# A change to a kernel

A Trainium2 kernel in raw Bass. Each change is traced through the code before it is run; then its result is given, and at the end why.

## The inputs

From the reference program:

~~~python
D_MODEL = 1024
BATCH = 1
SEQ = 512
DEPTH = 1
GROUP_HEADS = 4
HEAD_DIM = 64
GROUP_WIDTH = GROUP_HEADS * HEAD_DIM
N_GROUPS = 4
D_MIX = N_GROUPS * GROUP_WIDTH
IN_SIZES = (GROUP_WIDTH, GROUP_WIDTH, GROUP_WIDTH, GROUP_WIDTH, GROUP_HEADS, GROUP_HEADS, GROUP_WIDTH, GROUP_WIDTH, GROUP_WIDTH, GROUP_WIDTH, GROUP_WIDTH, GROUP_WIDTH, GROUP_WIDTH, GROUP_WIDTH, GROUP_WIDTH, GROUP_WIDTH)
N_IN = sum(IN_SIZES)
MLSTM_F_OFFSET = 4 * GROUP_WIDTH + GROUP_HEADS
MLSTM_CHUNK = 64
HGRN_CHUNK = 64
SCONV_WIDTH = 3
MOBA_BLOCK = 256
MOBA_TOPK = 3
MOBA_QCHUNK = 32
REL_BUCKETS = 32
REL_MAX_DIST = 128
N_MEM = 256
CROSS_HEADS = 4
CROSS_HEAD_DIM = 128
CROSS_WIDTH = CROSS_HEADS * CROSS_HEAD_DIM
D_FF = 2816
FFN_CONV_WIDTH = 3
RMS_EPS = 1e-6
NEG_BIG = -1e30
DEPTH_2 = 2
A_Q_HEADS = 8
A_KV_HEADS = 2
A_GROUP = A_Q_HEADS // A_KV_HEADS
A_WINDOW = 128
A_BLOCK = 128
B_HEADS = 8
GRID_W = 64
NA_KH = 8
NA_KW = 16
RET_HEADS = 8
RET_DK = D_MODEL // RET_HEADS
RET_CHUNK = 128
def setup_inputs(seed=0):
    out = dict(first_inputs(seed))
    for name, value in second_inputs(seed + 1).items():
        if name != "x":
            out[name + "_2"] = value
    return out
def setup_inputs(seed=0):
    import zlib
    import numpy as np
    out = dict(_drawn_inputs(seed))
    spreads = {}
    factors = {'mlstm_norm': 3.037,
     'hgrn_norm': 2.92,
     'ffn_conv_b': 8.0,
     'attn_norm_e_2': 8.0,
     'q_norm_a_2': 8.0,
     'k_norm_a_2': 8.0,
     'sink_a_2': 6.083,
     'q_norm_b_2': 8.0,
     'k_norm_b_2': 8.0,
     'rpb_b_2': 8.0,
     'ret_norm_o_2': 4.645,
     'ret_gn_o_2': 8.0,
     'mlp_norm_2': 3.254}
    for name, (base, spread) in spreads.items():
        noise = np.random.default_rng([zlib.crc32(name.encode()), seed]).standard_normal(out[name].shape)
        drawn = base * np.exp(spread * noise) if base else spread * noise
        out[name] = jnp.asarray(drawn.astype(out[name].dtype))
    for name, factor in factors.items():
        out[name] = (out[name] * factor).astype(out[name].dtype)
    return out
~~~

## The kernel

This version passes the check below. Parts that the changes do not touch are left out, as marked.

~~~python
from contextlib import ExitStack
import numpy as np
import concourse.bass as bass
from concourse import mybir
F32 = mybir.dt.float32
F32R = mybir.dt.float32r
U32 = mybir.dt.uint32
ALU = mybir.AluOpType
ACT = mybir.ActivationFunctionType
AX_X = mybir.AxisListType.X
AX_XY = mybir.AxisListType.XY
P = 128
D = 1024
KT = D // P
N = 512
# ... lines 16 to 64 left out
RING = 4
# ... lines 66 to 87 left out
for _name, _w in (("ident", P), ("ones", P), ("col", 16), ("stat", NSTAT + P), ("pair", 8 * P), ("row", 4 * P),
# ... lines 89 to 91 left out
CONSTS = _c
EARLY_CONSTS = CCOL["stat"]
def _constants():
# ... lines 95 to 98 left out
    at("ident", P)[:] = np.eye(P)
# ... lines 100 to 129 left out
def build(nc, x_in, mem_in, w_in, par_in, con_in, moba_in, alibi_in, na_in, dist_in, out):
    with ExitStack() as ctx:
        def sb(name, shape, dt=F32):
            return ctx.enter_context(nc.sbuf_tensor(name, shape, dt))
        def sem(name):
            return ctx.enter_context(nc.semaphore(name))
# ... lines 136 to 138 left out
        out_ps = ctx.enter_context(nc.psum_tensor("out_ps", [P, 2, N], F32))
        x = sb("x", [P, KT, N])
        xh = sb("xh", [P, KT, N], F32R)
# ... lines 142 to 145 left out
        wh = sb("wh", [P, RING, KT * P], F32R)
# ... lines 147 to 156 left out
        con = sb("con", [P, CONSTS])
# ... lines 158 to 164 left out
        def c_(name, w, p0=0, p1=P):
            return con[p0:p1, CCOL[name]:CCOL[name] + w]
        ident = c_("ident", P)
# ... lines 168 to 189 left out
        limit_ps = (turn_ps[:, 0, :], turn_ps[:, 1, :], turn_ps[:, 0, :], out_ps[:, 1, :])
# ... lines 191 to 303 left out
        block_ready = sem("block_ready")
        high_made = sem("high_made")
# ... lines 306 to 376 left out
        def _(sp):
# ... lines 378 to 380 left out
            for k in range(1, RING):
                sp.dma_start(raw[:, k, :], w_in[k * P:(k + 1) * P, :]).then_inc(unit_in[k], 16)
                if k == 1:
                    sp.dma_start(con[:, 0:EARLY_CONSTS], con_in[:, 0:EARLY_CONSTS]).then_inc(early_constants_in, 16)
            sp.dma_start(con[:, EARLY_CONSTS:], con_in[:, EARLY_CONSTS:]).then_inc(constants_in, 16)
# ... lines 386 to 393 left out
        def _(pool):
            def lower(k, high):
                pool.wait_ge(high_split, high)
                for half in (slice(0, KT * P // 2), slice(KT * P // 2, KT * P)):
                    m = pool.tensor_tensor(wl[:, k, half], raw[:, k, half], wh[:, k, half].bitcast(F32), ALU.subtract)
# ... lines 399 to 410 left out
        def _(pe):
# ... lines 412 to 418 left out
            def products(n, nkt, h, l, width, fresh=None, summing=False, start=0, summed=0, bank=None, after=None):
                o = gemm_ps[:, n % 2 if bank is None else bank, 0:width]
                for kt in range(start, nkt):
# ... lines 422 to 424 left out
                    pe.matmul(o, wh[:, n % RING, w], h[:, kt, 0:width], start=(kt == 0), stop=False)
                    pe.matmul(o, wh[:, n % RING, w], l[:, kt, 0:width], start=False, stop=False)
# ... lines 427 to 439 left out
            def begun(n, first, end, h, l, o=None):
# ... lines 441 to 444 left out
                for kt in range(first, end):
                    pe.wait_ge(rhs_ready, blocks_split[0] + kt + 1)
                    w = slice(kt * P, (kt + 1) * P)
                    pe.matmul(o, wh[:, n % RING, w], h[:, kt, :], start=(kt == 0), stop=False)
                    pe.matmul(o, wh[:, n % RING, w], l[:, kt, :], start=False, stop=False)
                    pe.matmul(o, wl[:, n % RING, w], h[:, kt, :], start=False, stop=False)
            def piece(n, o, first, end, h, l):
                for kt in range(first, end):
                    w = slice(kt * P, (kt + 1) * P)
                    pe.matmul(o, wh[:, n % RING, w], h[:, kt, :], start=(kt == 0), stop=False)
                    pe.matmul(o, wh[:, n % RING, w], l[:, kt, :], start=False, stop=False)
# ... lines 456 to 458 left out
            def units(n0, count, h, l, nkt=KT, width=N, fresh=False, summing=False, summed=0, after=None):
                if fresh:
                    pe.wait_ge(unit_split, n0 + 1)
                    if n0 >= 2:
                        pe.wait_ge(emptied, n0 - 1)
                    products(n0, nkt, h, l, width, blocks_split[0], summing, summed=summed, after=after)
                    blocks_split[0] += nkt
                    n0, count = n0 + 1, count - 1
                first = n0
                while first < min(2, n0 + count):
                    unit(first, h, l, nkt, width)
                    first += 1
                rounds = (n0 + count - first) // RING
                if rounds:
                    with pe.Fori(0, rounds) as i:
                        for n in range(first, first + RING):
                            pe.wait_ge(unit_split, RING * i + (n + 1))
                            pe.wait_ge(emptied, RING * i + (n - 1))
                            products(n, nkt, h, l, width)
                for n in range(first + RING * rounds, n0 + count):
                    unit(n, h, l, nkt, width)
            def head_stat(b, squares, bank):
                take(square_ready)
                w = CCOL["stat"] + NSTAT
                for c in range(T):
                    a = b * HEAD_COLS + 2 * c
                    m = pe.matmul(bank[:, a:a + 2], squares[:, c * P:(c + 1) * P], con[:, w:w + 2], start=True, stop=True)
                m.then_inc(square_used, 1)
            def head_spread(b, inverse, bank):
                for c in range(T):
                    for s in range(2):
                        a = b * HEAD_COLS + 2 * c + s
                        m = pe.matmul(bank[s * HD:(s + 1) * HD, c * P:(c + 1) * P],
                                      inverse[:, a:a + 1].broadcast_to([P, HD]), ident, start=True, stop=True)
                m.then_inc(spread_ready, 1)
            def early_units(n0, h, l):
                pe.wait_ge(unit_split, n0 + 2)
                pe.wait_ge(emptied, n0)
                for kt in range(KT):
                    pe.wait_ge(rhs_ready, blocks_split[0] + kt + 1)
                    if kt == KT - 1:
                        column_sum(kt)
                    piece(n0, early_bank(n0, n0), kt, kt + 1, h, l)
                    if kt < KT - 1:
                        column_sum(kt)
                        if kt >= 3:
                            piece(n0 + 1, early_bank(n0, n0 + 1), kt - 3, kt - 2, h, l)
                blocks_split[0] += KT
                piece(n0 + 1, early_bank(n0, n0 + 1), KT - 4, KT, h, l)
                for n in (n0 + 2, n0 + 3):
                    pe.wait_ge(unit_split, n + 1)
                    piece(n, early_bank(n0, n), 0, KT, h, l)
            def next_unit(n, h, l):
                pe.wait_ge(unit_split, n + 1)
                pe.wait_ge(emptied, n - 3)
                piece(n, gemm_ps[:, n % 2, :], 0, KT, h, l)
            def column_sum(b, width=N, bank=0):
                take(square_ready)
                pe.matmul(turn_ps[:, bank, 0:width], ones, sq[:, b % 2, 0:width], start=(b == 0),
                          stop=(b == KT - 1)).then_inc(square_used, 1)
            def whole_sum():
                take(square_added, KT - 1)
                token_sums(square_sum, True, True).then_inc(square_used, 2)
            def normed_unit(n, h, l):
                pe.wait_ge(unit_split, n + 1)
                pe.wait_ge(emptied, n - 1)
                piece(n, gemm_ps[:, n % 2, :], 0, 2, h, l)
                spread_tokens()
                piece(n, gemm_ps[:, n % 2, :], 2, KT, h, l)
            def token_sums(squares, first, last):
                for c in range(T):
                    col = CCOL["col"] + 4 - c
                    m = pe.matmul(turn_ps[:, 0, 0:T], squares[:, c * P:(c + 1) * P], con[:, col:col + T],
                                  start=(first and c == 0), stop=(last and c == T - 1), skip_group_check=True)
                return m
            def token_norm(apart=1):
                take(square_added, KT - 1 - apart)
                token_sums(square_sum, True, False)
                if apart == 2:
                    take(square_made, KT - 1)
                    token_sums(sq[:, (KT - 2) % 2, :], False, False)
# ... lines 540 to 545 stand in the diff
                    m = pe.transpose(spread_rstd[:, c * P:(c + 1) * P], token_rstd[:, c:c + 1].broadcast_to([P, P]),
                                     ident)
                m.then_inc(rstd_spread, 1)
            def turn_values(blocks):
                for i, a in enumerate(blocks):
                    if i >= 2:
                        take(copied_v)
                    for t in range(a.shape[1] // P):
                        m = pe.transpose(turn_ps[:, i % 2, t * P:(t + 1) * P], a[:, t * P:(t + 1) * P], ident)
                    m.then_inc(turned_v, 1)
                take(copied_v, min(2, len(blocks)))
            def turn_memory_values():
                for b in range(4):
                    for c in range(2):
                        a = (b % 2) * M + c * P
                        m = pe.transpose(out_ps[:, b // 2, a:a + P], cross_vf[:, b, c * P:(c + 1) * P], ident)
                    if b % 2:
                        m.then_inc(turned_v, 1)
            def crossed(i, first, end):
                n = FIRST["co"]
                o = (score_ps, gemm_ps)[i][:, n % 2, :]
                for kt in range(first, end):
                    w = slice((4 * i + kt) * P, (4 * i + kt + 1) * P)
                    pe.matmul(o, wh[:, n % RING, w], cross_h[:, kt, :], start=(kt == 0), stop=False)
                    pe.matmul(o, wh[:, n % RING, w], cross_l[:, kt, :], start=False, stop=False)
                    m = pe.matmul(o, wl[:, n % RING, w], cross_h[:, kt, :], start=False, stop=(kt == 3))
                return m
            def cross_attention(items):
                groups0 = taken.get(group_used, 0)
                cq, co = FIRST["cross_q"], FIRST["co"]
                def scores(i, it):
                    if i >= 2:
                        take(exp_ready)
                    if it["first"]:
                        pe.wait_ge(emptied, cq + it["group"] + 1)
                    for s in range(2):
                        m = pe.matmul(score_ps[:, i % 2, s * M:(s + 1) * M], it["q"][s], it["k"], start=True, stop=True)
                    m.then_inc(scores_ready, 1)
                def turned(i, it):
                    take(probs_ready)
                    for s in range(2):
                        for c in range(2):
                            m = pe.transpose(turn_ps[:, i % 2, (2 * c + s) * P:(2 * c + s + 1) * P],
                                             y[:, i % 3, s * M + c * P:s * M + (c + 1) * P], ident)
                    m.then_inc(probs_turned, 1)
                def values(i, it):
                    take(probs_copied)
                    if it["first"] and it["group"] >= 2:
                        pe.wait_ge(group_used, groups0 + it["group"] - 1)
                    for c in range(2):
                        m = pe.matmul(out_ps[:, it["group"] % 2, it["out"]], it["v"][c],
                                      y[:, 3 + i % 2, c * M:(c + 1) * M], start=(c == 0), stop=(c == 1))
                    m.then_inc(item_done, 1)
                n = len(items)
                for i in range(n + 3):
                    if i < n:
                        scores(i, items[i])
                    if i >= 3:
                        values(i - 3, items[i - 3])
                    if 2 <= i < n + 2:
                        turned(i - 2, items[i - 2])
                    if i in QUERY_UNITS:
                        unit(cq + QUERY_UNITS[i], xh, xl)
                    if i == n:
                        pe.wait_ge(unit_split, co + 1)
                        pe.wait_ge(emptied, co - 1)
                        pe.wait_ge(group_used, groups0 + 1)
                        crossed(1, 0, 1)
                    if i == n + 1:
                        pe.wait_ge(group_used, groups0 + 2)
                        crossed(1, 1, 2)
                take(exp_ready, 2)
                crossed(0, 0, 2)
                pe.wait_ge(group_used, groups0 + 3)
                crossed(0, 2, 3)
                crossed(1, 2, 3)
                pe.wait_ge(group_used, groups0 + 4)
                crossed(0, 3, 4)
                crossed(1, 3, 4).then_inc(unit_done, 1)
                taken[group_used] = groups0 + 4
            def pair_attention(items, between=lambda i: None, wide=False):
# ... lines 627 to 634 left out
                def turned(i, it):
                    take(probs_ready)
                    for s in range(2):
                        a = pair_probs(i, s, it["nk"], wide)
                        for c in range(it["nk"] // P):
                            t = slice(c * P, (c + 1) * P)
                            m = pe.transpose(turn_ps[:, s, t], a[:, t], ident)
                    m.then_inc(probs_turned, 1)
                def values(i, it):
# ... lines 644 to 646 left out
                    for c in range(chunks):
                        for s in range(2):
                            o = out_ps[s * HD:(s + 1) * HD, it["group"] % 2, it["tile"] * P:(it["tile"] + 1) * P]
# ... lines 650 to 665 left out
            def weighted(h, w, j, **flags):
                return pe.matmul(out_ps[(h % 2) * HD:(h % 2 + 1) * HD, h // 2, j * P:N],
                                 values1[:, j, h * HD:(h + 1) * HD], w[:, j * N + j * P:(j + 1) * N], **flags)
            filled = [0]
            def fill(count=1):
                for _ in range(count):
                    unit(later_unit(filled[0]), xh, xl)
                    filled[0] += 1
            def turn_attended(b):
                for t in range(T):
                    m = pe.transpose(turn_ps[:, 0, t * P:(t + 1) * P], proj1[:, A_V + b, t * P:(t + 1) * P], ident)
                m.then_inc(turned_v, 1)
            def limits(h):
                pe.matmul(limit_ps[h], con[:, CCOL["row"] + h * P:CCOL["row"] + (h + 1) * P],
                          gate_a, start=True, stop=True).then_inc(bound_ready, 1)
            def mlstm():
# ... lines 682 to 689 left out
                def outputs(k):
                    p, j = divmod(k, T)
                    take(weights_ready)
                    for s in range(2):
                        pe.matmul(out_ps[s * HD:(s + 1) * HD, p, j * P:N],
                                  values1[:, j, (2 * p + s) * HD:(2 * p + s + 1) * HD], gated_scores(2 * p + s, j),
                                  start=(j == 0), stop=(j == T - 1))
                    for s in range(2):
                        h = 2 * p + s
                        m = pe.matmul(turn_ps[32 * s:32 * s + 4, 1, j * P:N],
                                      con[:, CCOL["col"] + 4 - h:CCOL["col"] + 8 - h], gated_scores(h, j),
# ... lines 701 to 705 left out
                for i in range(2):
                    for t in range(T):
                        m = pe.transpose(gemm_ps[:, i, t * P:(t + 1) * P], proj1[:, M_V + i, t * P:(t + 1) * P], ident)
# ... lines 709 to 724 left out
            def spread_one(b, rows):
                w = CCOL["pair"] + b * P
                pe.matmul(gemm_ps[:, b % 2, :], con[:, w:w + P], rows, start=True, stop=True).then_inc(spread_ready, 1)
# ... lines 728 to 764 left out
            def mix_rows(u, first, end):
# ... lines 766 to 768 left out
                for k in range(first, end):
# ... lines 770 to 776 left out
                    pe.matmul(o, wh[:, n % RING, w], xh[:, kt, :], start=(k == 0), stop=False)
                    pe.matmul(o, wh[:, n % RING, w], xl[:, kt, :], start=False, stop=False)
# ... lines 779 to 781 left out
            def hgrn():
                pe.wait_ge(bias_added, 4)
                for i in range(2):
                    for t in range(T):
                        m = pe.transpose(turn_ps[:, i, t * P:(t + 1) * P], proj1[:, H_I + i, t * P:(t + 1) * P], ident)
# ... lines 787 to 790 left out
                for t in range(T):
                    m = pe.transpose(score_ps[:, 0, 4 * t:4 * t + 4], gate_b[0:4, t * P:(t + 1) * P], ident[0:4, 0:4])
# ... lines 793 to 804 left out
                for b in range(2):
                    if b == 0:
                        take(level_ready)
                        far(0, turn_ps)
                        far(1, out_ps)
# ... lines 810 to 843 left out
            def retention(h, s):
# ... lines 845 to 850 left out
                def values(j):
                    take(weights_ready)
                    for c in range(2):
                        for i, (vp, wp) in enumerate(((0, 0), (0, 1), (1, 0))):
                            m = pe.matmul(out_ps[:, c, :], values_hl[vp][:, j, c * P:(c + 1) * P], ret_w[wp][:, j, :],
# ... lines 856 to 858 left out
                if s == 0:
# ... lines 860 to 864 left out
                    for i, a in enumerate((v0, v1)):
                        for t in range(T):
                            m = pe.transpose(turn_ps[:, i, t * P:(t + 1) * P], a[:, t * P:(t + 1) * P], ident)
# ... lines 868 to 882 left out
                        values(j)
                elif s == 4:
                    take(square_added)
                    if h in TOKEN_HEADS:
                        token_sums(sq[:, 0, :], True, True).then_inc(square_used, 1)
                    else:
                        pe.matmul(turn_ps[:, 0, :], ones, sq[:, 0, :], start=True, stop=True).then_inc(square_used, 1)
                    take(square_made, 2)
                elif h in TOKEN_HEADS:
                    spread_tokens()
            def high_products(n, o):
                pe.wait_ge(high_split, n + 1)
                for kt in range(KT):
                    if n == 0:
                        pe.wait_ge(rhs_ready, kt + 1)
                    w = slice(kt * P, (kt + 1) * P)
                    pe.matmul(o, wh[:, n % RING, w], xh[:, kt, :], start=(kt == 0), stop=False)
                    pe.matmul(o, wh[:, n % RING, w], xl[:, kt, :], start=False, stop=False)
            def low_products(n, o):
                pe.wait_ge(unit_split, n + 1)
                for kt in range(KT):
                    m = pe.matmul(o, wl[:, n % RING, kt * P:(kt + 1) * P], xh[:, kt, :], start=False, stop=(kt == KT - 1))
                m.then_inc(unit_done, 1)
            for n in range(4):
                high_products(n, first_bank(n))
                if n == 1:
                    pe.wait_ge(early_constants_in, 16)
                    take(square_added, KT - 2)
                    token_sums(square_sum, True, False)
                    take(square_made, KT)
                    token_sums(sq[:, (KT - 1) % 2, :], False, True).then_inc(square_used, 2)
                low_products(n, first_bank(n))
                if n == 1:
                    spread_tokens()
            blocks_split[0] += KT
            for n in (4, 5, 6):
                pe.wait_ge(unit_split, n + 1)
                pe.wait_ge(emptied, n - 3 if n < 6 else n - 1)
                piece(n, first_bank(n), 0, KT, xh, xl)
            hgrn()
            mlstm()
            pair_attention(pair_items("moba"), finish_mixers, wide=True)
            take(spread_used, 2)
            def memory_sum(b):
                take(square_ready)
                pe.matmul(turn_ps[:, 1, 0:M], ones, mem_sq[:, b % 2, :], start=(b == 0),
                          stop=(b == KT - 1)).then_inc(square_used, 1)
            mix = FIRST["mix"]
            for u in range(KT):
                if u < 2:
                    mix_rows(u, 4, KT)
                else:
                    unit(mix + u, xh, xl)
                if u == 1:
                    blocks_split[0] += 6
                if u < 4:
                    memory_sum(2 * u)
                    memory_sum(2 * u + 1)
            token_norm()
            for u in range(8):
                unit(FIRST["memory"] + u, mem_h, mem_l, width=M)
                if u >= 2:
                    column_sum(u - 2)
            units(FIRST["cross_q"], 1, xh, xl, fresh=True, summing=True, summed=KT - 2)
            pe.wait_ge(emptied, FIRST["memory"] + 8)
            turn_memory_values()
            unit(FIRST["cross_q"] + 1, xh, xl)
            take(copied_v, 2)
            cross_attention(cross_items())
            for n in range(FIRST["co"] + 1, FIRST["co"] + U_CO):
                pe.wait_ge(unit_split, n + 1)
                pe.wait_ge(emptied, n - 1)
                for i, o in enumerate((score_ps[:, n % 2, :], gemm_ps[:, n % 2, :])):
                    for kt in range(4):
                        w = slice((4 * i + kt) * P, (4 * i + kt + 1) * P)
                        pe.matmul(o, wh[:, n % RING, w], cross_h[:, kt, :], start=(kt == 0), stop=False)
                        pe.matmul(o, wh[:, n % RING, w], cross_l[:, kt, :], start=False, stop=False)
                        last = pe.matmul(o, wl[:, n % RING, w], cross_h[:, kt, :], start=False, stop=(kt == 3))
                    if i == 0 and n == FIRST["co"] + U_CO - 1:
                        last.then_inc(half_crossed, 1)
# ... lines 963 to 968 stand in the diff
            units(fup0 + 6, 2 * FF1_PARTS[0] - 6, xh, xl)
            for p in (1, 2):
                units(FIRST[f"fup{p}"], 2 * FF1_PARTS[p], xh, xl)
                units(FIRST[f"fdown{p - 1}"], KT, *hidden[(p - 1) % 2], nkt=FF1_PARTS[p - 1], fresh=True)
            units(FIRST["fdown2"], KT, *hidden[0], nkt=FF1_PARTS[2], fresh=True)
            token_norm()
            even, even_out = FIRST["even_in"], FIRST["even_out"]
            def query_stat(b):
# ... lines 977 to 982 stand in the diff
            query_stat(1)
            query_stat(2)
            next_unit(even + 5, xh, xl)
            query_stat(3)
            query_stat(4)
            unit(even + 6, xh, xl)
            take(rows_ready)
            query_spread(4, score_ps[:, 0, :])
            query_spread(0, score_ps[:, 1, :])
            for t in range(T):
                m = pe.transpose(turn_ps[:, 0, t * P:(t + 1) * P], proj2[:, E_AV, t * P:(t + 1) * P], ident)
            m.then_inc(turned_v, 1)
            pe.wait_ge(unit_split, even + 8)
            pe.wait_ge(emptied, even + 6)
            piece(even + 7, gemm_ps[:, 0, :], 0, 4, xh, xl)
            take(spread_used)
            query_spread(1, score_ps[:, 0, :])
            take(spread_used)
            query_spread(2, score_ps[:, 1, :])
            piece(even + 7, gemm_ps[:, 0, :], 4, KT, xh, xl)
            take(spread_used, 2)
            def neighbour_stat(b):
                head_stat(b, y[:, 7 + b % 2, :], gemm_ps[:, 0, :])
            def neighbour_spread(b):
                head_spread(b, neighbour_std, gemm_ps[:, 0, :])
            def turn_neighbour(k):
                pe.wait_ge(emptied, even + 15 + k)
                for t in range(T):
                    m = pe.transpose(gemm_ps[:, 1, t * P:(t + 1) * P], proj2[:, E_BV + k, t * P:(t + 1) * P], ident)
                m.then_inc(turned_v, 1)
            def prepare_neighbour(i):
                if i == 1:
                    take(copied_v)
                    take(spread_used)
                if 1 <= i <= 8:
                    neighbour_stat(i - 1)
                if i in WINDOW_PIECES:
                    u, first, end = WINDOW_PIECES[i]
                    if first == 0:
                        pe.wait_ge(unit_split, even + u + 1)
                        pe.wait_ge(emptied, even + (7 if u == 8 else u))
                        if u > 14:
                            take(copied_v)
                    piece(even + u, gemm_ps[:, 1, :], first, end, xh, xl)
                if i == 0:
                    pe.wait_ge(emptied, even + 8)
                    query_spread(3, gemm_ps[:, 0, :])
                if i in WINDOW_TURNS:
                    turn_neighbour(WINDOW_TURNS[i])
                if i == 10:
                    take(rows_ready)
                if 10 < i <= 18:
                    take(spread_used)
                if 10 <= i <= 17:
                    neighbour_spread(SPREAD_ORDER[i - 10])
            pair_attention(pair_items("window"), prepare_neighbour)
            outputs0 = taken[group_used]
            def window_part(i):
                if i in LAST_PIECES:
                    piece(even + 17, gemm_ps[:, 1, :], *LAST_PIECES[i], xh, xl)
                if i == 3:
                    turn_neighbour(3)
                for u, first, end in OUT_PIECES.get(i, []):
                    if first == 0:
                        pe.wait_ge(unit_split, even_out + u + 1)
                        if u == 0:
                            take(copied_v)
                        if i == 17:
                            pe.wait_ge(scores_used, taken[scores_used] + 1)
                    if end <= 4:
                        pe.wait_ge(rhs_ready, blocks_split[0] + end)
                    else:
                        pe.wait_ge(group_used, outputs0 + end - 4)
                    piece(even_out + u, out_banks[u], first, end, xh, xl)
            pair_attention(pair_items("neighbour"), window_part)
            blocks_split[0] += 4
            pe.wait_ge(group_used, outputs0 + 4)
            for u in range(4):
                piece(even_out + u, out_banks[u], 7 if u < 2 else 4, KT, xh, xl)
            for u in range(4, KT):
# ... lines 1063 to 1124 left out
        def _(act):
# ... lines 1126 to 1137 left out
            def raise_to(n):
                while raised[0] <= min(n, UNITS - 1):
# ... lines 1140 to 1143 left out
                    act.activation(wh[:, k % RING, :], raw[:, k % RING, :], ACT.Copy).then_inc(high_split, 1)
# ... lines 1145 to 1183 left out
            def added_to(n0, count):
                def ready(b):
                    take(block_ready)
                    if b < count:
# ... lines 1188 to 1195 left out
            def cross_attention(items):
# ... lines 1197 to 1209 left out
                def outputs(i, it):
                    act.wait_ge(item_done, items0 + i + 1)
                    act.activation(cross_h[:, it["group"], :], out_ps[:, it["group"] % 2, :],
# ... lines 1213 to 1224 left out
            def pair_attention(items, whole=False, between=lambda i: None, wide=False):
# ... lines 1226 to 1243 left out
                def outputs(i, it):
                    act.wait_ge(item_done, items0 + i + 1)
                    if whole:
                        act.activation(y[:, 5 + it["group"], :], out_ps[:, it["group"] % 2, :],
                                       ACT.Identity).then_inc(high_ready, 1)
                        return
                    o, a = xh[:, it["to"], :], out_ps[:, it["group"] % 2, :]
# ... lines 1251 to 1271 left out
            def fill(count=1):
                for _ in range(count):
# ... lines 1274 to 1295 left out
            def mlstm():
# ... lines 1297 to 1308 left out
                for b in range(2):
                    m = act.activation(mixed_m[:, b, :], out_ps[:, b, :], ACT.Identity)
# ... lines 1311 to 1336 left out
            def hgrn():
# ... lines 1338 to 1378 left out
                for b in range(2):
# ... lines 1380 to 1385 left out
                    for s in range(2):
                        take(far_ready)
                        w, ps = weights[s], turn_ps if b or not s else out_ps
# ... lines 1389 to 1404 left out
                for b in range(2):
                    m = act.activation(mixed[:, b, :], out_ps[:, b, :], ACT.Identity)
# ... lines 1407 to 1414 left out
            def retention(h, s):
# ... lines 1416 to 1426 left out
                elif s == 3:
# ... lines 1428 to 1431 left out
                    for c in range(2):
                        act.activation(sq[:, c, :], out_ps[:, c, :], ACT.Square).then_inc(square_made, 1)
# ... lines 1434 to 1514 left out
            for b in range(2):
                take(turned_v)
                act.activation(cross_v[:, :, b * M:(b + 1) * M].rearrange("p t (b c) -> p t b c", c=P),
                               out_ps[:, b, :].rearrange("p (b t c) -> p t b c", t=2, c=P),
# ... lines 1519 to 1533 left out
            raise_to(FIRST["fup0"] + 3)
# ... lines 1535 to 1543 left out
            even, even_out = FIRST["even_in"], FIRST["even_out"]
            raise_to(even + 3)
            for b in range(5):
                act.wait_ge(emptied, even + b + 1)
# ... lines 1548 to 1550 left out
                raise_to(even + 4 + b)
# ... lines 1552 to 1556 left out
            raise_to(even + 9)
            copy_values([values_a])
            raise_to(even + 10)
            def copy_neighbour(k):
                copy_values([values_b[:, :, k * P:(k + 1) * P]], gemm_ps[:, 1:2, :])
            def prepare_neighbour(i):
                if i in WINDOW_TURNS:
                    copy_neighbour(WINDOW_TURNS[i])
                if i < 8:
                    act.wait_ge(emptied, even + 6 + i + 1)
# ... lines 1567 to 1573 left out
                if i in WINDOW_RAISES:
                    raise_to(even + WINDOW_RAISES[i])
# ... lines 1576 to 1630 left out
        def _(dve):
# ... lines 1632 to 1679 left out
            def fill(count=1):
                for _ in range(count):
# ... lines 1682 to 1722 left out
            def cross_attention(items):
# ... lines 1724 to 1738 left out
                def outputs(it):
                    take(high_ready)
                    b = it["group"]
                    done(dve.tensor_tensor(cross_l[:, b, :], out_ps[:, b % 2, :], cross_h[:, b, :].bitcast(F32),
# ... lines 1743 to 1755 left out
            def pair_attention(items, between=lambda i: None, whole=False, wide=False):
# ... lines 1757 to 1781 left out
                def outputs(it):
# ... lines 1783 to 1786 left out
                    h, l, a = xh[:, it["to"], :], xl[:, it["to"], :], out_ps[:, it["group"] % 2, :]
# ... lines 1788 to 1852 left out
            def hgrn():
# ... lines 1854 to 1913 left out
                for b in range(2):
                    if not b:
                        fill(FILL_START)
                    def scores(lev):
                        mask = con[:, CCOL["level"] + lev * P:CCOL["level"] + (lev + 1) * P].bitcast(U32)
# ... lines 1919 to 1949 left out
            def retention(h, s):
# ... lines 1951 to 1968 left out
                elif s == 3:
# ... lines 1970 to 1974 left out
                    for c in range(2):
                        stt(tmp[:, c, :], out_ps[:, c, :], p_("gn", 2 * h + c), head_in[h % 2][:, 4 + c, :],
# ... lines 1977 to 2020 left out
            def gated():
# ... lines 2022 to 2024 left out
                for p in range(len(FF1_PARTS)):
                    for i in range(FF1_PARTS[p]):
                        n, t, u = FIRST[f"fup{p}"] + 2 * i, tmp[:, b % 2, :], padded[b % 2]
                        scaled(n, u[:, 2:N + 2], ps=early_bank(FIRST["fup0"], n))
# ... lines 2029 to 2031 left out
                        done(dve.tensor_tensor(t, sq[:, b % 2, :], early_bank(FIRST["fup0"], n + 1), ALU.mult), emptied)
# ... lines 2033 to 2138 left out
            even, even_out = FIRST["even_in"], FIRST["even_out"]
            def project(u, bank=None):
                if u < 6:
                    scaled(even + u, proj2[:, u, :], ps=early_bank(even, even + u))
                else:
                    scaled(even + u, proj2[:, u, :].rearrange("p (c r) -> p r c", r=8), bank=bank,
# ... lines 2145 to 2344 left out
~~~

## The check

Each version is built for the chip and then run in the instruction-level simulator with its race detector on. The run must end, and the outputs must be finite and agree with the reference within bounds. A version can fail by a data race, a semaphore race, a deadlock, NaN or inf, wrong values, a read of memory that it has not written, or a refusal by the build. The simulator fills memory that was never written with NaN and refuses most reads of bytes that still belong to an earlier tile.

## Change 1, to the kernel above

~~~diff
--- before.py
+++ after.py
@@ -540,6 +540,9 @@
                 take(square_made, 1 if apart == 2 else KT)
                 token_sums(sq[:, (KT - 1) % 2, :], False, True).then_inc(square_used, 2)
                 spread_tokens()
+            def keep_clock(count, n):
+                for i in range(count):
+                    pe.matmul(out_ps[:, i % 2, :], wh[:, (n - 1) % RING, 0:P], xh[:, 0, :], start=True, stop=True)
             def spread_tokens():
                 take(token_rstd_ready)
                 for c in range(T):
@@ -963,6 +966,7 @@
                 last.then_inc(unit_done, 1)
             token_norm(apart=2)
             fup0 = FIRST["fup0"]
+            keep_clock(13, fup0)
             early_units(fup0, xh, xl)
             for n in (fup0 + 4, fup0 + 5):
                 next_unit(n, xh, xl)
@@ -977,6 +981,7 @@
                 head_stat(b, sq[:, b % 2, :], turn_ps[:, 0, :])
             def query_spread(b, bank):
                 head_spread(b, query_std, bank)
+            keep_clock(13, even)
             early_units(even, xh, xl)
             query_stat(0)
             next_unit(even + 4, xh, xl)
~~~

### Trace

1. The hunks.
- Hunk 1 defines `keep_clock(count, n)`: `count` matmuls into `out_ps[:, i % 2, :]`, stationary `wh[:, (n - 1) % RING, 0:P]`, moving `xh[:, 0, :]`, `start=True, stop=True`. It has no wait and no increment.
- Hunk 2 calls `keep_clock(13, fup0)` between `token_norm(apart=2)` and `early_units(fup0, xh, xl)`.
- Hunk 3 calls `keep_clock(13, even)` after `token_norm()` and before `early_units(even, xh, xl)`.

2. Legality. `wh` is `[P, RING, KT * P]` F32R, so `0:P` gives 128x128. `xh` is `[P, KT, N]` F32R, so the moving operand is 128x512. The output is 512 fp32, or 2048 bytes, which is one PSUM bank. Both operands have the types and the memory used by `piece`. This closes: no refusal follows from the operands.

3. Trips. i=0 writes `out_ps` bank 0, i=1 bank 1, i=6 bank 0, i=12 bank 0: seven writes to bank 0 and six to bank 1. All are on one PE queue, and the Trainium skill's tensor engine page says matmuls start and complete in program order. Each has `start=True`, so none depends on an earlier sum. No increment is added, so no semaphore count shifts.

4. Does anything else still use `out_ps` at the first call? The cross attention's outputs are read by ACT and DVE. Its PE part ends with `pe.wait_ge(group_used, groups0 + 4)`, and the later co units write `score_ps` and `gemm_ps`. The cross readers are therefore closed by that wait. The definitions of `spread_rstd` and `early_bank` are left out, so a clash of those with `out_ps` is neither shown nor excluded.

5. Who writes `xh[:, 0, :]`, and when? `token_norm` ends in `spread_tokens()`, which takes `token_rstd_ready`, transposes into `spread_rstd` and gives `rstd_spread`. The next PE code is `early_units`, which for kt=0 does `pe.wait_ge(rhs_ready, blocks_split[0] + 1)` before `piece(..., 0, 1, h, l)`, then `column_sum(0)` with its own `take(square_ready)`. For kt=3 it waits for `blocks_split[0] + 4`, and for kt=7 for `blocks_split[0] + 8`. So a fresh set of eight blocks of `xh` is still being delivered at this point, block by block.

6. Could block 0 be finished before `spread_tokens` returns? `token_norm` has already summed one set of squares. `early_units` then sums a second set, one block per trip. On ACT, `added_to` has `ready(b)` begin with `take(block_ready)`. This fits a chain: the first norm's rstd is spread, the normed result is added to x, `block_ready` rises, the split makes `xh`, and `rhs_ready` rises. In that chain block 0 is written only after `rstd_spread`, while `keep_clock` sits just after that increment and before the first `rhs_ready` wait. The body of `ready` is left out, but the printed waits agree only comfortably with this order.

7. Running the first call under that chain: PE signals `rstd_spread` and issues 13 reads of `xh[:, 0, :]` at once. The other engines take the signal, add block 0 and write `xh[:, 0, :]`. Nothing makes the 13 reads wait for that write, nor the write wait for the reads, since `keep_clock` signals nothing. Read and write of the same SBUF bytes are unordered. The discarded product does not remove the access.

8. Stationary slot: `(fup0 - 1) % 4` equals `(fup0 + 3) % 4`. ACT has `raise_to(FIRST["fup0"] + 3)`, whose activation writes all of `wh[:, k % RING, :]`, so unit `fup0 + 3` goes into exactly the slot read. The last co unit's `last.then_inc(unit_done, 1)` comes before `keep_clock`, so the old contents are already declared used. PE waits for that unit's split only in `early_units`, with `pe.wait_ge(unit_split, n + 1)` at n = fup0+3. Whether `token_rstd_ready` orders the rewrite is in left-out lines; it is a second possible race.

9. The second call repeats both: `xh` block 0 is waited for only inside `early_units(even, ...)`, and `raise_to(even + 3)` writes slot `(even - 1) % 4`.

10. Are the results harmed? The `out_ps` products are not consumed in the printed lines, and later groups in it open with `start=True`. Stale `xh` was written earlier for cross_q, so no unwritten read arises. No new wait exists, so no deadlock comes from the change.

11. Weighing: the unguarded read of `xh[:, 0, :]` before its `rhs_ready` wait is met first, at the fup0 call. The `wh` slot shared with unit `fup0 + 3` comes next. Both are data races; wrong values are unlikely, as the products are discarded. The forecast is that the race detector reports a data race on `xh`, or on `wh`. What remains for a pass is that left-out lines order both writes ahead of `spread_tokens` or after the 13 reads.

Verdict before the run: it fails with a data race (chance of passing: 10 in 100).

### Result

The version failed with a data race.

~~~text
RaceCondition: Single-core race (core 0)
WRITE(xh) without proper synchronization with prior op READ(xh) which is PE instruction #1807, but this WRITE is only synchronized with PE instructions through #1794.
Prior Instruction I-2278 :  PE Matmult out=[dt.float32@out_ps_set:[[1024, 128], [1, 512]]] in=[dt.float32r@xh_set:[[4096, 128], [1, 512]], dt.float32r@wh_set:[[4096, 128], [1, 128]]] start_tensor_calc=True stop_tensor_calc=True tile_size=(128, 128) tile_position=(0, 0) 
Current Instruction I-10807 : ACT Activation wait:S[block_ready]>=9 out=[dt.float32r@xh_set:[[4096, 128], [1, 512]]] in=[dt.float32@x_set:[[4096, 128], [1, 512]], 0, dt.float32@par_set+40:[[261, 128], [1, 1]], 0] func=ActivationFunctionType.Copy  update:S[high_made]++1
~~~

## Trying a fix

Step 7 found it: PE #1795 to #1807 are the 13 `keep_clock` matmuls, #1807 reading `xh`; ACT's Copy, waiting `block_ready` >= 9, is ordered only through #1794. Step 8's `wh` slot is likely the same slip. Loaded constants cure both, at both calls.

~~~diff
--- before.py
+++ after.py
@@ -541,7 +541,7 @@
                 token_sums(sq[:, (KT - 1) % 2, :], False, True).then_inc(square_used, 2)
                 spread_tokens()
-            def keep_clock(count, n):
+            def keep_clock(count):
                 for i in range(count):
-                    pe.matmul(out_ps[:, i % 2, :], wh[:, (n - 1) % RING, 0:P], xh[:, 0, :], start=True, stop=True)
+                    pe.matmul(out_ps[:, i % 2, :], ident, con[:, 0:N], start=True, stop=True)
             def spread_tokens():
                 take(token_rstd_ready)
@@ -967,5 +967,5 @@
             token_norm(apart=2)
             fup0 = FIRST["fup0"]
-            keep_clock(13, fup0)
+            keep_clock(13)
             early_units(fup0, xh, xl)
             for n in (fup0 + 4, fup0 + 5):
@@ -982,5 +982,5 @@
             def query_spread(b, bank):
                 head_spread(b, query_std, bank)
-            keep_clock(13, even)
+            keep_clock(13)
             early_units(even, xh, xl)
             query_stat(0)
~~~

`con` is filled by the two constant loads, and no printed line writes it again, so neither `xh` nor `wh` keeps an unordered reader. Its tables exceed 512 columns, and F32 constants already serve as both matmul operands. No count or space changes. The remaining risk is `out_ps`: a left-out reader, or `spread_rstd` lying there, could race; the first run reported neither. A pass is likely. Chance of passing: 85 in 100.

The patched version passed the check.

The run confirms that the simulator finds no race with constant operands, at both calls together; the patched version was not run on a chip. `con[:, 0:N]` reaches past `EARLY_CONSTS`, so it needs both constant loads. No printed line has PE wait for the second load, but the passing run shows that this read is ordered after it. The patch cures the fault: the `xh` and `wh` reads are gone, and no wait is added. All 13 matmuls per call stay, but their operands are now F32 instead of F32R. That #1795 to #1807 are exactly the `keep_clock` matmuls is likely, inferred from the count.

## Why change 1 failed

An operand may be overwritten only after its last read has been ordered before the write; the skill's architecture page states that engines run in parallel and synchronise only through semaphores. Before the change, the PE queue had no read of block 0 of `xh` between `spread_tokens()` and the `rhs_ready` wait in `early_units`, so no filler read needed an order. The change put 13 such reads there, and the write of block 0 by ACT is ordered after none of them.

On a chip the overlap is a real hazard, but the printed code takes these products nowhere: each is a `start=True` sum in `out_ps` that no printed line consumes. Whether a run would give wrong output is therefore not settled (not run).

The trace in hindsight. The forecast was right, and steps 5 to 7 decided it. Step 6 leaned on the left-out body of `ready`; the message's wait on `block_ready` and update of `high_made` fit its chain, though the message does not name `rstd_spread`.

Step 8's second suspicion, the `wh` slot rewritten for `fup0 + 3`, stays open: the message reports a conflict on `xh` only, and left-out lines decide it, so step 11's flat "Both are data races" claims more than was shown. The message also reports one write only, so step 9's claim that the second call repeats both conflicts is inferred. The patched version does not have it, as `keep_clock` no longer reads `wh`. Step 4's doubt about `spread_rstd` and `early_bank` against `out_ps` is answered for the simulator only: the patched version still writes both `out_ps` banks at both places.

To carry over. When reads are added after the last increment that another engine waits on, check who next overwrites their operands. Unless the writer waits, directly or through other engines, for an increment that comes at or after those reads, they hold back no writer. Operands that nothing overwrites, such as loaded constants, are one way to avoid this; an increment that the writer waits for is another.
